# A change to a kernel

A Trainium2 kernel in raw Bass for eight cores. Each change is traced through the code before it is run; then its result is given, and at the end why.

## The inputs

From the reference program:

~~~python
D_MODEL = 1024
BATCH = 8
SEQ = 4096
DEPTH = 1
DEC_BATCH = 8
DEC_SEQ = 64
CHUNK = 64
HEAD_DIM = 64
SSM_WIDTH = D_MODEL // 2
SSM_HEADS = SSM_WIDTH // HEAD_DIM
SSM_GROUPS = 2
D_STATE = 128
CONV_W = 4
CONV_DIM = SSM_WIDTH + 2 * SSM_GROUPS * D_STATE
ATTN_WIDTH = D_MODEL - SSM_WIDTH
ATTN_HEADS = ATTN_WIDTH // HEAD_DIM
KV_HEADS = 2
Q_PER_KV = ATTN_HEADS // KV_HEADS
WINDOW = 128
WIN_CHUNKS = WINDOW // CHUNK
D_FF = 256 * math.ceil(8 * D_MODEL / (3 * 256))
IN_COLS = SSM_WIDTH + CONV_DIM + SSM_HEADS + ATTN_WIDTH + 2 * KV_HEADS * HEAD_DIM
V_COL_START = IN_COLS - KV_HEADS * HEAD_DIM
LN_EPS = 1e-5
RMS_EPS = 1e-5
DEEPNORM_ALPHA = (2.0 * DEPTH) ** 0.25
DEEPNORM_BETA = (8.0 * DEPTH) ** -0.25
def setup_inputs(seed: int = 0) -> dict:
    key = jax.random.key(seed)
    ks = jax.random.split(key, 24)
    f32 = jnp.float32
    def nrm(k, shape, scale):
        return scale * jax.random.normal(k, shape, f32)
    x_prompt = nrm(ks[0], (BATCH, SEQ, D_MODEL), 1.0)
    x_sample = nrm(ks[1], (DEC_BATCH, DEC_SEQ, D_MODEL), 1.0)
    state_conv = nrm(ks[2], (DEPTH, DEC_BATCH, CONV_W - 1, CONV_DIM), 1.0)
    state_ssm = nrm(ks[3], (DEPTH, DEC_BATCH, SSM_HEADS, HEAD_DIM, D_STATE), 0.1)
    cache_k = nrm(ks[4], (DEPTH, DEC_BATCH, WINDOW, KV_HEADS, HEAD_DIM), 1.0)
    cache_v = nrm(ks[5], (DEPTH, DEC_BATCH, WINDOW, KV_HEADS, HEAD_DIM), 1.0)
    w_in = nrm(ks[6], (DEPTH, D_MODEL, IN_COLS), D_MODEL ** -0.5)
    w_in = w_in * jnp.where(jnp.arange(IN_COLS) >= V_COL_START, DEEPNORM_BETA, 1.0).astype(f32)
    conv_w = nrm(ks[7], (DEPTH, CONV_W, CONV_DIM), CONV_W ** -0.5)
    conv_b = nrm(ks[8], (DEPTH, CONV_DIM), 0.01)
    dt0 = jnp.exp(jax.random.uniform(ks[9], (DEPTH, SSM_HEADS), f32, math.log(1e-3), math.log(1e-1)))
    dt_bias = dt0 + jnp.log(-jnp.expm1(-dt0))
    a_log = jnp.log(jax.random.uniform(ks[10], (DEPTH, SSM_HEADS), f32, 1.0, 16.0))
    d_skip = 1.0 + nrm(ks[11], (DEPTH, SSM_HEADS), 0.1)
    ssm_norm_w = 1.0 + nrm(ks[12], (DEPTH, SSM_WIDTH), 0.02)
    attn_sinks = nrm(ks[13], (DEPTH, ATTN_HEADS), 0.5)
    w_out = nrm(ks[14], (DEPTH, D_MODEL, D_MODEL), DEEPNORM_BETA * D_MODEL ** -0.5)
    ln1_g = 1.0 + nrm(ks[15], (DEPTH, D_MODEL), 0.02)
    ln1_b = nrm(ks[16], (DEPTH, D_MODEL), 0.02)
    w_gate = nrm(ks[17], (DEPTH, D_MODEL, D_FF), D_MODEL ** -0.5)
    w_up = nrm(ks[18], (DEPTH, D_MODEL, D_FF), D_MODEL ** -0.5)
    w_down = nrm(ks[19], (DEPTH, D_FF, D_MODEL), DEEPNORM_BETA * D_FF ** -0.5)
    ln2_g = 1.0 + nrm(ks[20], (DEPTH, D_MODEL), 0.02)
    ln2_b = nrm(ks[21], (DEPTH, D_MODEL), 0.02)
    return {'x_prompt': x_prompt, 'x_sample': x_sample, 'state_conv': state_conv, 'state_ssm': state_ssm,
            'cache_k': cache_k, 'cache_v': cache_v, 'w_in': w_in, 'conv_w': conv_w, 'conv_b': conv_b,
            'dt_bias': dt_bias, 'a_log': a_log, 'd_skip': d_skip, 'ssm_norm_w': ssm_norm_w,
            'attn_sinks': attn_sinks, 'w_out': w_out, 'ln1_g': ln1_g, 'ln1_b': ln1_b, 'w_gate': w_gate,
            'w_up': w_up, 'w_down': w_down, 'ln2_g': ln2_g, 'ln2_b': ln2_b}
~~~

## The kernel

This version passes the check below. Parts that the changes do not touch are left out, as marked.

~~~python
import numpy as np
import ml_dtypes
from contextlib import ExitStack
import concourse.bass as bass
import concourse.mybir as mybir
from concourse.bass_utils import run_bass_kernel_spmd
F32 = mybir.dt.float32
BF16 = mybir.dt.bfloat16
F32R = mybir.dt.float32r
AF = mybir.ActivationFunctionType
ALU = mybir.AluOpType
ALPHA = 2.0 ** 0.25
LN_EPS = 1e-5
RMS_EPS = 1e-5
IDF, TRI, MST, ONE, CW, CBI, DTB, ALOG, SNK, TOKM, MHALF = 0, 128, 256, 384, 512, 544, 552, 560, 568, 576, 577
G1C, B1C, DSK, WN, L1G, L1B, L2G, L2B, NCF = 584, 592, 600, 608, 1120, 2144, 3168, 4192, 5216
IDB, BIAS, NCB = 0, 128, 2176
NPC, RING = 43, 6
P_Z, P_Q, P_KV, P_X, P_G, P_D = 0, 2, 4, 5, 9, 31
def interleave(main, side, first=0):
    out, n, done = [], len(main) - first, 0
    for k, item in enumerate(main):
        out.append(item)
        if k >= first:
            due = len(side) * (k - first + 1) // n
            out += side[done:due]
            done = due
    return out + side[done:]
def build(NP=32):
    nc = bass.Bass("TRN2", target_bir_lowering=False)
    TALL = NP * 128
    NT = NP // 4 + 1
    LAST = NT - 1
    NB = [1] + [4] * (NP // 4)
    def g0(t):
        return 4 * t - 3 if t else 0
    def row0(t, b):
        return (4 * (t - 1) + b) * 128
    def din(name, shape, dt=F32):
        return nc.dram_tensor(name, shape, dt, kind="ExternalInput").ap()
    def dout(name, shape, dt=F32):
        return nc.dram_tensor(name, shape, dt, kind="ExternalOutput").ap()
# ... lines 43 to 47 left out
    cf_d = din("cf", [128, NCF])
# ... lines 49 to 63 left out
    wscr = nc.dram_tensor("wscr", [NPC, 128, 2048], BF16, kind="Internal").ap()
    wscr_v = [wscr[i].rearrange("p (k c) -> p k c", c=256) for i in range(NPC)]
    es = ExitStack()
    with es:
        def sb(name, shape, dt=F32):
            return es.enter_context(nc.sbuf_tensor("sb_" + name, shape, dt))
        def sem(name):
            return es.enter_context(nc.semaphore(name))
        cf = sb("cf", [128, NCF])
# ... lines 73 to 76 left out
        slots = [sb(f"slot{i}", [128, 8, 256], BF16) for i in range(RING)]
# ... lines 78 to 80 left out
        xb = hT[:].rearrange("p a b -> p (a b)").rearrange("p (b c) -> p b c", b=4)
# ... lines 82 to 88 left out
        def sample(*dims):
            n, o = int(np.prod(dims)), taken[0]
            taken[0] += n
            ap = free_b[:, o:o + n]
            return ap if len(dims) == 1 else ap.rearrange("p (a b) -> p a b", b=dims[1])
        decay_s = sample(2048).bitcast(F32).rearrange("p (h l) -> p h l", h=8)
        MT_s, xT_s, UPP_s, UQ_s = sample(8, 128), sample(8, 128), sample(8, 128), sample(4, 128)
# ... lines 96 to 99 left out
        UPP = sb("up", [128, 8, 512], BF16)
        UQ = sb("uq", [128, 4, 512], BF16)
        UZ = sb("uz", [128, 4, 512], BF16)
# ... lines 103 to 105 left out
        MT = [pre_ld[:, 1024 + 512 * i:1536 + 512 * i].bitcast(BF16).rearrange("p (h l) -> p h l", h=8)
              for i in range(2)]
        L_t = sb("L", [128, 8, 128])
        L = L_t[:]
# ... lines 110 to 117 left out
        halo = sb("halo", [128, 8, 3], BF16)
        halo_s = sb("halo_s", [128, 8, 3])
        S = sb("S", [128, 512])
        Sbf = sb("Sb", [128, 512], BF16)
        F1 = [sb(f"F1{i}", [128, 512]) for i in range(2)]
        acc = F1
# ... lines 124 to 128 left out
        PT = [xT[:, 2 * i:2 * i + 2, :] for i in range(2)]
# ... lines 130 to 142 left out
        def ln_small(k):
            return {n_: sb(f"{k}_{n_}", [128, w]) for n_, w in (("st", 12), ("mv", 2), ("ve", 1), ("rstd", 1), ("nmr", 1))}
        ln1 = [ln_small(f"l1{i}") for i in range(5)]
        ln2 = [ln_small(f"l2{i}") for i in range(5)]
        def ix(t, b):
            return b if t else 4
        def nd(t):
            return 5 if t == 1 else 4
        def rows(t, b):
            return hb[t % 2][b] if t else hbS
        def cols(b):
            return slice(b * 128, (b + 1) * 128)
        def x_of(t, kc, b):
            return xT[:, kc, cols(b)] if t else xT_s[:, kc, :]
        def up_of(t, c, b):
            return UPP[:, c, cols(b)] if t else UPP_s[:, c, :]
        def pre_of(t):
            return Upre if t else Upre_s
        def decay_of(t):
            return decay if t else decay_s
        def MT_of(t, par):
            return MT[par] if t else MT_s
        def e_of(t, k, b):
            n8 = nd(t if t else 1) * 8
            o = k * n8 + 8 * ix(t, b)
            return edt[:, o:o + 8]
        banks = [es.enter_context(nc.psum_tensor(f"bank{2 * i}", [128, 1024], F32)) for i in range(4)]
        def bank(k):
            return banks[k // 2][:, k % 2 * 512:(k % 2 + 1) * 512]
        def pair(k):
            return banks[k // 2][:]
        def cfc(off, n):
            return cf[:, off:off + n]
# ... lines 176 to 184 left out
            "pe_dn", "pe_ini", "pe_gus", "pe_hts"))
        act_ab, act_tap, act_silu, act_dt, act_edt, act_sb, act_sq, act_n1, act_n2, act_kvo = map(sem, (
            "act_ab", "act_tap", "act_silu", "act_dt", "act_edt", "act_sb", "act_sq", "act_n1", "act_n2", "act_kvo"))
        dve_init, dve_kvh, dve_hal, dve_halo, dve_cv, dve_dt, dve_dtA, dve_cum, dve_L, dve_xdt, dve_xdte, dve_MT = map(
            sem, ("dve_init", "dve_kvh", "dve_hal", "dve_halo", "dve_cv", "dve_dt", "dve_dtA", "dve_cum", "dve_L",
                  "dve_xdt", "dve_xdte", "dve_MT"))
        dve_S, dve_F1, dve_g, dve_gn, dve_den, dve_l1, dve_l2, dve_so, dve_hts, dve_zs = map(sem, (
            "dve_S", "dve_F1", "dve_g", "dve_gn", "dve_den", "dve_l1", "dve_l2", "dve_so", "dve_hts", "dve_zs"))
        pool_rms, pool_l1, pool_l2, pool_h, pool_y = map(sem, (
            "pool_rms", "pool_l1", "pool_l2", "pool_h", "pool_y"))
        d_cf, d_cb, d_halo, d_ini, d_out, d_tok, d_tail, d_so, d_wout, d_wdt = map(sem, (
            "d_cf", "d_cb", "d_halo", "d_ini", "d_out", "d_tok", "d_tail", "d_so", "d_wout", "d_wdt"))
        d_conv = [sem(f"d_conv{i}") for i in range(15)]
        d_first = [sem(f"d_first{i}") for i in range(P_G)]
        d_store = [sem(f"d_store{i}") for i in range(P_G)]
        d_xbs, d_xs, d_ys, d_rows = sem("d_xbs"), sem("d_xs"), sem("d_ys"), sem("d_rows")
# ... lines 201 to 204 left out
        def chunks(w):
            return 8 if w < P_D or (w - P_D) % 3 < 2 else 6
# ... lines 207 to 218 left out
                        if st == "st" and (tt, b) in ((0, 0), (LAST, 3)):
                            s_.append(("so", tt, 0))
                slots_.append(s_)
            return slots_
        def projections(t):
            out = [("kvh", t, 0)]
            tiles = [0, 1] if t == 1 else [t]
            for st, n in (("z", 2), ("q", 2), ("k", 1), ("v", 1), ("kvo", 1), ("hal", 1), ("x", 4)):
                for i in range(n):
                    out += [(st, u, i) for u in tiles if st != "kvo" or u in (0, LAST)]
                if st == "v":
                    out.append(("dt", t, 0))
            return out
        def norm2(t):
            return [(t, b) for b in range(4)] + ([(0, 0)] if t == 1 else [])
        ORDER = [("xb", 0, 0), ("xb", 1, 0), ("ini", 0, 0), ("xt", 0, 0)] + [("xt", 1, c) for c in range(4)]
        left = []
        for t in range(1, NT + 1):
            side = list(left)
            if t > 2:
                for n, (u, b) in enumerate(norm2(t - 2)):
                    side.insert(min(len(side), 2 * n + 1), ("la", u, b))
                side += [("lb", u, b) for u, b in norm2(t - 2)]
            if t > 1:
                side += [("ht", t - 1, c) for c in range(8)]
                if t == 2:
                    side += [("hts", 0, 0), ("ha", 0, 0)]
                side += [("ha", t - 1, 0)]
            proj = projections(t) if t < NT else []
            ORDER += interleave(proj, side, 1) if proj else side
            conv = []
            for u in ([0, 1] if t == 1 else [t] if t < NT else []):
                for c in range(9):
                    conv += [("cv", u, c)] if c < 8 else [("halo", u, 0)]
                    conv += [("cs", u, c - 1)] if c else []
            gu = [("gu", t - 1, i) for i in range(11)] if t > 1 else []
            ORDER += interleave(gu, conv) if gu else conv
            if t + 1 < NT:
                ORDER.append(("xb", t + 1, 0))
            dn = [("dn", t - 1, u) for u in range(4 * nd(t - 1))] if t > 1 else []
            xts = [("xt", t + 1, c) for c in range(4)] if t + 1 < NT else []
# ... lines 260 to 277 left out
            stage_count[item[0]] = stage_count.get(item[0], 0) + 1
            seq[item] = stage_count[item[0]]
        def no(st, t, i=0):
            return seq[(st, t, i)]
        LOADS, load_no, slot_sum = [], {}, []
        for it in range(1, NT + 1):
            for t, ws in ((it, range(P_G)), (it - 1, range(P_G, NPC))):
                if 1 <= t < NT:
                    for w in ws:
                        n = load_no[(t, w)] = len(LOADS)
                        LOADS.append((t, w))
                        slot_sum.append((slot_sum[n - RING] if n >= RING else 0) + 16 * (n >= P_G))
        def group(w):
            return ((w - P_G) // 2, 2) if w < P_D else (11 + (w - P_D) // 3, 3)
        def slot_of(t, w):
            return load_no[(max(t, 1), w)] % RING
        def piece_here(e, t, w):
            n = load_no[(max(t, 1), w)]
            if n < P_G:
                e.wait_ge(d_first[w], 16)
            else:
                e.wait_ge(d_slot[n % RING], slot_sum[n])
        def used(t, w):
            if w < 2:
                return pe_z, no("z", t, w)
            if w < 4:
                return pe_q, 2 * no("q", t, w - 2)
            if w == P_KV:
                if t in (1, LAST):
                    return pe_kvo, 1 if t == 1 else 2
                return pe_v, no("v", t)
            if w < P_G:
                return (pe_tail, 4 + w - P_X + 1) if t == LAST else (pe_x, 2 * no("x", t, w - P_X))
            if w < P_D:
                i, up = (w - P_G) // 2, (w - P_G) % 2
                return (pe_gus, 2 * i + 1 + up) if t == 1 else (pe_gu, 4 * no("gu", t, i) - 1 + up)
            return pe_dn, no("dn", t, (w - P_D) // 3 * nd(t) + nd(t) - 1)
        def kbs(gb):
            return [1] if gb == 1 else [0, 1]
        HN, n = {}, 0
        for st, t, i in ORDER:
# ... lines 319 to 324 left out
        EV, BK = {}, {}
        def ev_part(key, less):
            return EV[key][0], EV[key][1] - less
        def sp_program():
            e = nc.sync
            e.dma_start(out=cb[:], in_=cb_d[:, :]).then_inc(d_cb, 16)
            e.dma_start(out=cf[:, 0:L1G], in_=cf_d[:, 0:L1G]).then_inc(d_cf, 16)
            e.dma_start(out=halo_s[:].rearrange("p a b -> p (a b)"), in_=halo_d[:, :]).then_inc(d_halo, 16)
            e.dma_start(out=kvtok[:, 0:128], in_=ck_d[:, :]).then_inc(d_ini, 16)
            e.dma_start(out=kvtok[:, 128:256], in_=cv_d[:, :]).then_inc(d_ini, 16)
            e.dma_start(out=sbuf_s[:], in_=sinit_d[:, :]).then_inc(d_ini, 16)
            def load(n):
                t, w = LOADS[n]
                e.wait_ge(*used(*LOADS[n - RING]))
                if w < P_G:
                    e.wait_ge(d_store[w], 16)
                elif t == 1:
                    e.wait_ge(d_conv[group(w)[0]], 16 * group(w)[1])
                nk = chunks(w)
                e.dma_start(out=slots[n % RING][:, 0:nk, :], in_=wscr_v[w][:, 0:nk, :]).then_inc(d_slot[n % RING], 16)
            def store(w):
                piece_here(e, 1, w)
                e.dma_start(out=wscr_v[w], in_=slots[w % RING][:]).then_inc(d_store[w], 16)
            def load_x(t):
                for b in range(4):
                    if t >= 3:
                        e.wait_ge(d_y[t % 2][b], 16 * ((t - 1) // 2))
                    r0 = row0(t, b)
                    e.dma_start(out=hb[t % 2][b][:], in_=x_d[r0:r0 + 128, :]).then_inc(d_x[b], 16)
            for w in range(P_G):
                store(w)
            e.dma_start(out=hbS[0:64, :], in_=xs_d[:, :]).then_inc(d_xs, 16)
            load_x(1)
            e.dma_start(out=cf[:, L1G:], in_=cf_d[:, L1G:]).then_inc(d_rows, 16)
            for n in range(P_G, len(LOADS)):
                t, w = LOADS[n]
                if w == P_D and t + 1 < NT:
                    load_x(t + 1)
                load(n)
            e.wait_ge(d_out, 16 * 2)
            e.wait_ge(d_tok, 16 * 4)
            e.wait_ge(d_tail, 16 * 2)
            e.wait_ge(d_so, 16 * 2)
            e.wait_ge(d_ys, 16)
            for j in range(2):
                for b in range(4):
                    e.wait_ge(d_y[j][b], 16 * len(range(2 - j, NT, 2)))
        def pool_program():
            e = nc.gpsimd
            def convert(w):
                n = chunks(w) * 256
                e.dma_start(out=wscr[w][:, 0:n], in_=wp_d[w][:, 0:n]).then_inc(d_conv[group(w)[0]], 16)
            def rsqrt(var, s, mine, n):
                e.tensor_scalar(out=s["ve"][:], in0=var, scalar1=LN_EPS, scalar2=None, op0=ALU.add).then_inc(mine, 1)
                e.wait_ge(mine, n + 1)
                e.tensor_tensor(out=s["rstd"][:], in0=s["ve"][:], in1=mhalf, op=ALU.pow).then_inc(mine, 1)
                e.wait_ge(mine, n + 2)
                e.tensor_scalar(out=s["nmr"][:], in0=s["mv"][:, 0:1], scalar1=s["rstd"][:], scalar2=-1.0, op0=ALU.mult,
                                op1=ALU.mult).then_inc(mine, 1)
            def affine(dst, gcol, bcol, mine, n):
                e.tensor_tensor(out=dst[:], in0=dst[:], in1=cfc(gcol, 1024), op=ALU.mult).then_inc(mine, 1)
                e.wait_ge(mine, n + 1)
                e.tensor_tensor(out=dst[:], in0=dst[:], in1=cfc(bcol, 1024), op=ALU.add).then_inc(mine, 1)
            def load_cast(w):
                n = load_no[(1, w)]
                if n >= RING:
                    e.wait_ge(*used(1, LOADS[n - RING][1]))
                    e.wait_ge(d_store[LOADS[n - RING][1]], 16)
                e.dma_start(out=slots[n % RING][:].rearrange("p k c -> p (k c)"), in_=wp_d[w]).then_inc(d_first[w], 16)
            def load_rows(t):
                for b in range(4):
                    r0 = row0(t, b)
                    e.dma_start(out=xb[:, b, :], in_=x_d[r0:r0 + 128, :]).then_inc(d_xb[b], 16)
            l1n, l2n, hn, yn = [0], [0], [0], [0]
            for st, t, i in ORDER:
                gb = g0(t) + i
                if st == "xb":
                    if t == 0:
                        e.dma_start(out=xb_s[0:64, :], in_=xs_d[:, :]).then_inc(d_xbs, 16)
                        load_cast(0)
                    else:
                        if t > 2:
                            e.wait_ge(pe_gu, 4 * no("gu", t - 2, 10))
                        if t != 2:
                            load_rows(t)
                        if t == 1:
                            for w in range(1, RING):
                                load_cast(w)
                            e.dma_start(out=wdt[:].rearrange("p k c -> p (k c)"), in_=w_dt_d[:, :]).then_inc(d_wdt, 16)
                            for w in range(RING, P_G):
                                load_cast(w)
                            e.dma_start(out=wout[:].rearrange("p k c -> p (k c)"), in_=w_out_d[:, :]).then_inc(d_wout, 16)
                            e.wait_ge(pe_xt, no("xt", 1, 3))
                            load_rows(2)
                            for w in range(P_G, NPC):
                                convert(w)
                elif st == "kvo":
                    e.wait_ge(act_kvo, no("kvo", t))
                    if t == 0:
                        e.dma_start(out=ks_d[0:64, :], in_=ck_d[64:128, :]).then_inc(d_out, 16)
                        e.dma_start(out=vs_d[0:64, :], in_=cv_d[64:128, :]).then_inc(d_out, 16)
                        e.dma_start(out=ks_d[64:128, :], in_=kvtok[0:64, 0:128]).then_inc(d_tok, 16)
                        e.dma_start(out=vs_d[64:128, :], in_=kvtok[0:64, 128:256]).then_inc(d_tok, 16)
# ... lines 428 to 438 left out
                elif st == "oa":
                    e.wait_ge(dve_l1, 3 * no("oa", t, i))
                    rsqrt(ln1[ix(t, i)]["mv"][:, 1:2], ln1[ix(t, i)], pool_l1, l1n[0])
                    l1n[0] += 3
                elif st == "ha":
                    e.wait_ge(*((pe_ht, no("ht", t, 7)) if t else (pe_hts, 1)))
                    if t == 0:
                        e.wait_ge(d_rows, 16)
                    for b in range(NB[t]):
                        affine(rows(t, b), L1G, L1B, pool_h, hn[0])
                        hn[0] += 2
                elif st == "la":
                    e.wait_ge(dve_l2, 3 * no("la", t, i))
                    rsqrt(ln2[ix(t, i)]["mv"][:, 1:2], ln2[ix(t, i)], pool_l2, l2n[0])
                    l2n[0] += 3
# ... lines 454 to 463 left out
        def pe_program():
            e = nc.tensor
            def claim(ks, key, n=1):
                for k in ks:
                    if released[k]:
                        e.wait_ge(*released[k])
                emptied[ks[0]] += n
                for k in ks:
                    released[k] = (evac[ks[0]], emptied[ks[0]])
                EV[key], BK[key] = released[ks[0]], ks[0]
                return ks[0]
            rot = {"dense": 0, "pair": 0, "ht": 0, "dn": 0, "gu": 0}
            def dense(key, n=1):
                rot["dense"] += 1
                return bank(claim([rot["dense"] % 4], key, n))
            def two(key, n=1, tail_=False):
                rot["pair"] += 1
                k = 2 + 2 * (rot["pair"] % 3) if not tail_ else 4 + 2 * (rot["pair"] % 2)
                return claim([k, k + 1], key, n)
            e.wait_ge(d_cb, 16)
            for st, t, i in ORDER:
                nb, gb = (NB[t] if t < NT else 0), g0(t) + i
                T, par = nb * 128, gb % 2
                if st == "xt":
                    k = two(("xt", t, i))
                    pt = bank(k).bitcast(BF16)
                    if t == 0:
                        e.wait_ge(d_xbs, 16)
                        e.wait_ge(dve_init, 1)
                        for c in range(8):
                            m = e.transpose(pt[:, cols(c)], xb_s[:, cols(c)], ident_b)
# ... lines 495 to 498 left out
                            for b in range(4):
                                m = e.transpose(pt[:, cols(4 * c + b)], xb[:, b, cols(2 * i + c)], ident_b)
                    m.then_inc(pe_xt, 1)
                elif st == "ini":
                    e.wait_ge(d_ini, 48)
                    e.wait_ge(d_cf, 16)
                    pt = bank(two(("ini", 0), 2))
                    e.transpose(pt[:, 0:128], kvtok[:, 0:128], ident_f).then_inc(pe_ini, 1)
                    pt = bank(two(("ini", 1), 2))
                    for c in range(4):
                        m = e.transpose(pt[:, cols(c)], sbuf_s[:, cols(c)], ident_f)
                    m.then_inc(pe_ini, 1)
                elif st == "z":
                    if i == 0:
                        for c in range(nb):
                            e.wait_ge(*EV[("xt", t, c)])
                    piece_here(e, t, P_Z + i)
                    sl = slots[slot_of(t, P_Z + i)]
                    for b in range(0, nb, 2):
                        pt = dense(("z", t, i, b))
                        for bb in range(b, min(b + 2, nb)):
                            for kc in range(8):
                                m = e.matmul(pt[:, (bb - b) * 256:(bb - b + 1) * 256], x_of(t, kc, bb), sl[:, kc, :],
                                             start=kc == 0, stop=kc == 7)
                        m.then_inc(pe_z if b + 2 >= nb else pe_zh, 1)
                elif st in ("q", "x"):
                    w = (P_Q if st == "q" else P_X) + i
                    piece_here(e, t, w)
                    sl = slots[slot_of(t, w)]
                    for cc in range(2):
                        pt = dense((st, t, 2 * i + cc))
                        for kc in range(8):
                            m = e.matmul(pt[:, 0:T], sl[:, kc, cols(cc)], xT[:, kc, :] if t else xT_s[:, kc, :],
                                         start=kc == 0, stop=kc == 7)
# ... lines 533 to 567 left out
                elif st == "dtb":
# ... lines 569 to 572 left out
                    e.matmul(bank(k)[:, 0:n8], tri_f, d2, start=True, stop=True)
                    e.matmul(bank(k)[:, n8:2 * n8], ones_f, d2, start=True, stop=True).then_inc(pe_cum, 1)
                elif st == "sc":
                    b, g = i // 2, i % 2
                    gb = g0(t) + b
                    if b == 0:
                        e.wait_ge(dve_kvh, t + 1)
                        e.wait_ge(*EV[("k", t)])
                        for f in (2, 3):
                            e.wait_ge(*EV[("q", t, f)])
                    k = two(("sc", t, i))
                    for kb in kbs(gb):
                        pt = bank(k + kb)
# ... lines 586 to 605 left out
                elif st == "fa":
                    if i == 0:
                        e.wait_ge(act_silu, no("cs", max(t, 1), 7))
                    k = two(("fa", t, i), 3)
                    for c in range(4):
# ... lines 611 to 624 left out
                elif st == "ya":
# ... lines 626 to 634 left out
                    else:
                        e.wait_ge(*EV[("ini", 1)])
                    for g in range(2):
                        m = e.matmul(bank(k + 1)[:, g * 256:(g + 1) * 256], up_of(t, 6 + g, i),
# ... lines 639 to 648 left out
                elif st == "so":
                    e.wait_ge(*EV[("st", t, nb - 1)])
                    k = two(("so", t))
                    for c in range(4):
# ... lines 653 to 716 left out
                elif st == "dn":
                    dq, b = i // nd(t), i % nd(t)
                    if i == 0:
                        e.wait_ge(*EV[("gu", t, 21, 1)])
                        if t == 1:
                            e.wait_ge(*EV[("gus", 10)])
# ... lines 723 to 734 left out
        def act_program():
# ... lines 736 to 739 left out
            for st, t, i in ORDER:
                nb, gb = (NB[t] if t < NT else 0), g0(t) + i
                T, par = nb * 128, gb % 2
                if st == "xt" and i % 2 == 0:
                    e.wait_ge(pe_xt, no("xt", t, i))
                    pt = bank(BK[("xt", t, i)]).bitcast(BF16)
                    if t == 0:
                        e.copy(out=xT_s[:].rearrange("p c t -> p (c t)"), in_=pt).then_inc(EV[("xt", t, i)][0], 1)
                    else:
                        e.copy(out=xT[:, 2 * i:2 * i + 2, :].rearrange("p c t -> p (c t)"), in_=pt).then_inc(
                            EV[("xt", t, i)][0], 1)
                elif st == "ini":
                    e.wait_ge(*ev_part(("ini", 1), 1))
                    e.copy(out=Sbf[:], in_=bank(BK[("ini", 1)])).then_inc(EV[("ini", 1)][0], 1)
                elif st == "z":
                    if i == 0 and t > 1:
                        e.wait_ge(dve_g, g0(t))
                    for b in range(0, nb, 2):
                        nn = min(2, nb - b)
# ... lines 759 to 770 left out
                elif st == "q":
                    e.wait_ge(pe_q, 2 * no("q", t, i) - 1)
                    e.copy(out=UQ[:, 2 * i, :] if t else UQ_s[:, 2 * i, :],
                           in_=bank(BK[("q", t, 2 * i)])[:, 0:T]).then_inc(EV[("q", t, 2 * i)][0], 1)
                elif st == "k":
                    e.wait_ge(pe_k, no("k", t))
                    e.wait_ge(dve_kvh, t + 1)
                    for g in range(2):
                        gs = slice(g * 64, (g + 1) * 64)
                        e.copy(out=kT[gs, g, 128:640] if t else kT_s[gs, g, 128:256],
                               in_=bank(BK[("k", t)])[gs, 0:T]).then_inc(EV[("k", t)][0], 1)
                elif st == "kvo":
                    if t:
                        e.wait_ge(d_tok, 32)
                    else:
                        e.wait_ge(dve_kvh, 1)
                    e.wait_ge(pe_kvo, no("kvo", t))
                    e.copy(out=kvtok[:], in_=bank(BK[("kvo", t)])[:, 0:256]).then_inc(EV[("kvo", t)][0], 1)
                    e.wait_ge(*EV[("kvo", t)])
                    e.nop().then_inc(act_kvo, 1)
                elif st == "x":
                    if i == 0:
# ... lines 793 to 796 left out
                    if t in (0, LAST):
                        p0, tl = (96, tail) if t else (32, tail_s)
                        if t and i == 0:
                            e.wait_ge(dve_g, g0(t))
                        e.wait_ge(pe_tail, (4 if t else 0) + i + 1)
                        e.copy(out=tl[p0:p0 + 32, i * 256:(i + 1) * 256],
                               in_=bank(BK[("tail", t, i)])[p0:p0 + 32, 0:256]).then_inc(EV[("tail", t, i)][0], 1)
                        if i == 3:
                            e.wait_ge(*EV[("tail", t, i)])
                            e.dma_start(out=(convp_d if t else convs_d)[:, :],
                                        in_=tl[125:128, :] if t else tl[61:64, :]).then_inc(d_tail, 16)
                elif st == "cv":
                    a = i % 2
                    if i >= 2:
                        e.wait_ge(act_silu, no("cs", t, i - 2))
                    elif t == 1:
                        e.wait_ge(act_silu, no("cs", 0, 6 + i))
                    elif t > 1 and i == 0:
                        e.wait_ge(dve_gn, 2 * g0(t))
                    e.wait_ge(*EV[("x", t, i)])
                    e.activation(out=acc[a][:, 0:T], in_=pre_of(t)[:, i, 0:T], func=AF.Identity,
                                 bias=cf[:, CBI + i:CBI + i + 1],
                                 scale=cf[:, CW + i * 4:CW + i * 4 + 1]).then_inc(act_tap, 1)
                elif st == "cs":
                    e.wait_ge(dve_cv, 3 * no("cv", t, i))
                    if i == 0 and t > 1:
                        e.wait_ge(pe_st, g0(t))
                    e.activation(out=UPP[:, i, :] if t else UPP_s[:, i, :], in_=acc[i % 2][:, 0:T],
                                 func=AF.Silu).then_inc(act_silu, 1)
                elif st == "dta":
                    n = no("dta", t)
                    e.wait_ge(dve_dt, 3 * n - 2)
                    e.activation(out=dtl[:, 0:nd(t), :], in_=dtw[:, 0:nd(t), :], func=AF.Exp,
                                 scale=-1.0).then_inc(act_dt, 1)
# ... lines 831 to 863 left out
                elif st == "st" and t or st == "so":
                    if st == "so":
                        e.wait_ge(dve_so, no("so", t))
                        e.dma_start(out=(ssmp_d if t else ssms_d)[:, :], in_=sbuf_s[:]).then_inc(d_so, 16)
                        if t:
# ... lines 869 to 871 left out
                    else:
                        e.wait_ge(dve_zs, 1)
                    e.wait_ge(pe_ya, gb + 1)
                    e.copy(out=Sbf[:], in_=S[:]).then_inc(act_sb, 1)
                elif st == "bb":
                    e.wait_ge(dve_g, gb + 1)
                    if gb > 1:
                        e.wait_ge(pool_rms, 2 * (gb - 1))
# ... lines 880 to 899 left out
                elif st == "gu":
                    for jj in range(2):
                        j = 2 * i + jj
                        e.wait_ge(pe_gu, 4 * no("gu", t, i) - 3 + 2 * jj)
                        if j >= 2:
                            e.wait_ge(*EV[("gu", t, j - 2, 1)])
                        else:
                            e.wait_ge(dve_g, g0(t + 1))
                            if t + 1 == LAST and j == 0:
                                e.wait_ge(d_tail, 32)
                        e.activation(out=sg[jj], in_=bank(BK[("gu", t, j, 0)]), func=AF.Silu).then_inc(
                            EV[("gu", t, j, 0)][0], 1)
                    if t == 1:
# ... lines 913 to 922 left out
        def dve_program():
# ... lines 924 to 934 left out
            e.memset(kT_s[:], 0.0)
            e.drain().then_inc(dve_init, 1)
            h3 = lambda x_: x_.rearrange("p (h d) -> p h d", h=8)
            l1n, l2n = [0], [0]
            def stats(src, s, mine, n):
                for hh in range(2):
                    e.bn_stats(out=s["st"][:, hh * 6:(hh + 1) * 6], in_=src[:, hh * 512:(hh + 1) * 512]).then_inc(mine, 1)
                e.wait_ge(mine, n + 2)
                e.bn_aggr(out=s["mv"][:], in_=s["st"][:]).then_inc(mine, 1)
            for st, t, i in ORDER:
                nb, gb = (NB[t] if t < NT else 0), g0(t) + i
                T, par = nb * 128, gb % 2
                if st == "xt" and i % 2 == 1:
                    e.wait_ge(pe_xt, no("xt", t, i))
                    e.tensor_copy(out=xT[:, 2 * i:2 * i + 2, :].rearrange("p c t -> p (c t)"),
                                  in_=bank(BK[("xt", t, i)]).bitcast(BF16)).then_inc(EV[("xt", t, i)][0], 1)
                elif st == "kvh":
                    if t > 1:
                        e.wait_ge(pe_pv, g0(t))
                        e.tensor_copy(out=kT[:, :, 0:128], in_=kT[:, :, 512:640])
                        e.tensor_copy(out=Vt[:, 0, :, 0:64], in_=Vt[:, 4, :, 0:64])
                    e.drain().then_inc(dve_kvh, 1)
                elif st == "ini":
                    e.wait_ge(pe_ini, 1)
                    for g in range(2):
                        gs = slice(g * 64, (g + 1) * 64)
                        e.tensor_copy(out=kT_s[gs, g, 0:128],
                                      in_=bank(BK[("ini", 0)])[gs, 0:128]).then_inc(EV[("ini", 0)][0], 1)
                    e.tensor_copy(out=Vt_s[:, 0, :, 0:64], in_=kvtok[:, 128:256].rearrange("p (g d) -> p g d", g=2))
                    e.wait_ge(pe_ini, 2)
                    e.tensor_copy(out=S[:], in_=bank(BK[("ini", 1)])).then_inc(EV[("ini", 1)][0], 1)
                    e.drain().then_inc(dve_kvh, 1)
                elif st == "q":
                    f = 2 * i + 1
                    e.wait_ge(pe_q, 2 * no("q", t, i))
                    e.tensor_copy(out=UQ[:, f, :] if t else UQ_s[:, f, :], in_=bank(BK[("q", t, f)])[:, 0:T]).then_inc(
                        EV[("q", t, f)][0], 1)
                elif st == "v":
# ... lines 973 to 976 left out
                elif st == "dt":
# ... lines 978 to 981 left out
                    e.tensor_tensor(out=dtpre[:, 0:n_, :],
                                    in0=bank(BK[("dt", t)])[:, 0:n_ * 8].rearrange("p (b h) -> p b h", h=8),
                                    in1=cfc(DTB, 8).unsqueeze(1).broadcast_to([128, n_, 8]),
                                    op=ALU.add).then_inc(EV[("dt", t)][0], 1)
                    e.wait_ge(*EV[("dt", t)])
                    e.scalar_tensor_tensor(out=dtw[:, 0:n_, :], in0=dtpre[:, 0:n_, :], scalar=-1.0,
                                           in1=dtpre[:, 0:n_, :], op0=ALU.mult, op1=ALU.max).then_inc(dve_dt, 1)
                elif st == "hal":
                    if t == 0:
                        e.wait_ge(d_halo, 16)
                    if t > 1:
                        e.wait_ge(pe_ya, g0(t))
                    e.tensor_copy(out=pre_of(t)[:, :, 0:3], in_=halo[:] if t else halo_s[:]).then_inc(dve_hal, 1)
                elif st == "x":
                    e.wait_ge(pe_x, 2 * no("x", t, i))
                    e.tensor_copy(out=pre_of(t)[:, 2 * i + 1, 3:3 + T],
                                  in_=bank(BK[("x", t, 2 * i + 1)])[:, 0:T]).then_inc(EV[("x", t, 2 * i + 1)][0], 1)
                elif st == "cv":
                    n, a = 3 * (no("cv", t, i) - 1), i % 2
                    e.wait_ge(act_tap, no("cv", t, i))
                    for k in range(1, 4):
                        if k > 1:
                            e.wait_ge(dve_cv, n + k - 1)
                        e.scalar_tensor_tensor(out=acc[a][:, 0:T], in0=pre_of(t)[:, i, k:k + T],
                                               scalar=cf[:, CW + i * 4 + k:CW + i * 4 + k + 1], in1=acc[a][:, 0:T],
                                               op0=ALU.mult, op1=ALU.add).then_inc(dve_cv, 1)
                elif st == "halo":
                    if 0 < t < LAST:
                        e.tensor_copy(out=halo[:], in_=Upre[:, :, T:T + 3]).then_inc(dve_halo, 1)
                    else:
                        e.nop().then_inc(dve_halo, 1)
# ... lines 1013 to 1096 left out
                    e.tensor_tensor(out=S[:], in0=bank(BK[("st", t, i)]), in1=S[:], op=ALU.add).then_inc(
                        EV[("st", t, i)][0], 1)
# ... lines 1099 to 1167 left out
                        e.tensor_tensor(out=act_b[:, j, :], in0=sg[jj], in1=bank(BK[("gu", t, j, 1)]),
                                        op=ALU.mult).then_inc(EV[("gu", t, j, 1)][0], 1)
# ... lines 1170 to 1195 left out
    cf = np.zeros((128, NCF), np.float32)
# ... lines 1197 to 1225 left out
    def cut(a):
        return a.reshape(-1, 128, 256).transpose(1, 0, 2).reshape(128, -1)
# ... lines 1228 to 1241 left out
_NC_CACHE = {}
def _run(NP, x_prompt, x_sample, state_conv, state_ssm, cache_k, cache_v, w_in, conv_w, conv_b, dt_bias,
# ... lines 1244 to 1246 left out
    cf, cb = _consts()
# ... lines 1248 to 1279 left out
    R = res.results
    def ssm(a):
        return np.asarray(a, f).reshape(128, 4, 128).transpose(1, 0, 2).reshape(8, 64, 128)
# ... lines 1283 to 1293 left out
def kernel(**inputs):
    inputs = {k: np.asarray(v) for k, v in inputs.items()}
    NP = inputs["x_prompt"].shape[1] // 128
    return _run(NP, **inputs)
~~~

## The check

Each version is built for the chip and then run in the instruction-level simulator with its race detector on. The run must end, and the outputs must be finite and agree with the reference within bounds. A version can fail by a data race, a semaphore race, a deadlock, NaN or inf, wrong values, a read of memory that it has not written, or a refusal by the build. The simulator fills memory that was never written with NaN and refuses most reads of bytes that still belong to an earlier tile. The race detector takes semaphore waits and drains, with what follows from them, as order. Queue order serves between TensorE's matmuls and transposes, except in the row-tile case below; on another engine it does not order a compute instruction's write after an earlier compute instruction's read, whatever the distance. It also counts as data races, when nothing orders them, two engines on one PSUM bank and 32-partition quadrant, reads included; two matmuls from different row tiles of one tiling mode into one bank and quadrant; and two Pool instructions in which different Q7 cores both read or both write the same 16 partitions, the cores being counted from each operand's start partition. A wait on an engine's compute instruction covers its earlier compute instructions. Most reads of SBUF or PSUM bytes last written under another tensor's name are refused, padding included.

## Change 1, to the kernel above

~~~diff
--- before.py
+++ after.py
@@ -17,6 +17,7 @@
 IDB, BIAS, NCB = 0, 128, 2176
 NPC, RING = 43, 6
 P_Z, P_Q, P_KV, P_X, P_G, P_D = 0, 2, 4, 5, 9, 31
+FIRST = (5, 6, 7, 8, 4, 2, 3, 0, 1)
 def interleave(main, side, first=0):
     out, n, done = [], len(main) - first, 0
     for k, item in enumerate(main):
@@ -222,16 +223,29 @@
             return slots_
         def projections(t):
             out = [("kvh", t, 0)]
-            tiles = [0, 1] if t == 1 else [t]
-            for st, n in (("z", 2), ("q", 2), ("k", 1), ("v", 1), ("kvo", 1), ("hal", 1), ("x", 4)):
+            for st, n in (("z", 2), ("q", 2), ("k", 1), ("v", 1), ("dt", 1), ("kvo", 1), ("hal", 1), ("x", 4)):
+                if st != "kvo" or t == LAST:
+                    out += [(st, t, i) for i in range(n)]
+            return out
+        def first_projections():
+            out = [("kvh", 1, 0), ("hal", 0, 0), ("hal", 1, 0)]
+            before_ = []
+            for i in range(4):
+                out += [("x", 0, i), ("x", 1, i)]
+                for u in (0, 1):
+                    for c in (2 * i, 2 * i + 1):
+                        out += [("cv", u, c)] + [("cs",) + p for p in before_]
+                        before_ = [(u, c)]
+            out += [("halo", 0, 0), ("halo", 1, 0)] + [("cs",) + p for p in before_]
+            for st, n in (("k", 1), ("v", 1), ("dt", 1), ("kvo", 1), ("q", 2), ("z", 2)):
                 for i in range(n):
-                    out += [(st, u, i) for u in tiles if st != "kvo" or u in (0, LAST)]
-                if st == "v":
-                    out.append(("dt", t, 0))
+                    out += [(st, u, i) for u in (0, 1) if (st, u) not in (("kvo", 1), ("dt", 0))]
+                if st == "kvo":
+                    out.append(("ini", 0, 0))
             return out
         def norm2(t):
             return [(t, b) for b in range(4)] + ([(0, 0)] if t == 1 else [])
-        ORDER = [("xb", 0, 0), ("xb", 1, 0), ("ini", 0, 0), ("xt", 0, 0)] + [("xt", 1, c) for c in range(4)]
+        ORDER = [("xb", 0, 0), ("xb", 1, 0), ("xt", 0, 0)] + [("xt", 1, c) for c in range(4)]
         left = []
         for t in range(1, NT + 1):
             side = list(left)
@@ -244,13 +258,13 @@
                 if t == 2:
                     side += [("hts", 0, 0), ("ha", 0, 0)]
                 side += [("ha", t - 1, 0)]
-            proj = projections(t) if t < NT else []
+            proj = first_projections() if t == 1 else projections(t) if t < NT else []
             ORDER += interleave(proj, side, 1) if proj else side
             conv = []
-            for u in ([0, 1] if t == 1 else [t] if t < NT else []):
+            if 1 < t < NT:
                 for c in range(9):
-                    conv += [("cv", u, c)] if c < 8 else [("halo", u, 0)]
-                    conv += [("cs", u, c - 1)] if c else []
+                    conv += [("cv", t, c)] if c < 8 else [("halo", t, 0)]
+                    conv += [("cs", t, c - 1)] if c else []
             gu = [("gu", t - 1, i) for i in range(11)] if t > 1 else []
             ORDER += interleave(gu, conv) if gu else conv
             if t + 1 < NT:
@@ -281,20 +295,20 @@
             return seq[(st, t, i)]
         LOADS, load_no, slot_sum = [], {}, []
         for it in range(1, NT + 1):
-            for t, ws in ((it, range(P_G)), (it - 1, range(P_G, NPC))):
+            for t, ws in ((it, range(P_G) if it > 1 else FIRST), (it - 1, range(P_G, NPC))):
                 if 1 <= t < NT:
                     for w in ws:
                         n = load_no[(t, w)] = len(LOADS)
                         LOADS.append((t, w))
-                        slot_sum.append((slot_sum[n - RING] if n >= RING else 0) + 16 * (n >= P_G))
+                        slot_sum.append((slot_sum[n - RING] if n >= RING else 0) + 16 * (n >= P_G + RING))
         def group(w):
             return ((w - P_G) // 2, 2) if w < P_D else (11 + (w - P_D) // 3, 3)
         def slot_of(t, w):
             return load_no[(max(t, 1), w)] % RING
         def piece_here(e, t, w):
             n = load_no[(max(t, 1), w)]
-            if n < P_G:
-                e.wait_ge(d_first[w], 16)
+            if n < P_G + RING:
+                e.wait_ge(d_first[w], 16 if n < P_G else 32)
             else:
                 e.wait_ge(d_slot[n % RING], slot_sum[n])
         def used(t, w):
@@ -344,20 +358,21 @@
                 e.dma_start(out=slots[n % RING][:, 0:nk, :], in_=wscr_v[w][:, 0:nk, :]).then_inc(d_slot[n % RING], 16)
             def store(w):
                 piece_here(e, 1, w)
-                e.dma_start(out=wscr_v[w], in_=slots[w % RING][:]).then_inc(d_store[w], 16)
+                e.dma_start(out=wscr_v[w], in_=slots[slot_of(1, w)][:]).then_inc(d_store[w], 16)
             def load_x(t):
                 for b in range(4):
                     if t >= 3:
                         e.wait_ge(d_y[t % 2][b], 16 * ((t - 1) // 2))
                     r0 = row0(t, b)
                     e.dma_start(out=hb[t % 2][b][:], in_=x_d[r0:r0 + 128, :]).then_inc(d_x[b], 16)
-            for w in range(P_G):
+            for w in FIRST:
                 store(w)
             e.dma_start(out=hbS[0:64, :], in_=xs_d[:, :]).then_inc(d_xs, 16)
             load_x(1)
-            e.dma_start(out=cf[:, L1G:], in_=cf_d[:, L1G:]).then_inc(d_rows, 16)
-            for n in range(P_G, len(LOADS)):
+            for n in range(P_G + RING, len(LOADS)):
                 t, w = LOADS[n]
+                if (t, w) == (1, P_G + 4):
+                    e.dma_start(out=cf[:, L1G:], in_=cf_d[:, L1G:]).then_inc(d_rows, 16)
                 if w == P_D and t + 1 < NT:
                     load_x(t + 1)
                 load(n)
@@ -391,6 +406,12 @@
                     e.wait_ge(*used(1, LOADS[n - RING][1]))
                     e.wait_ge(d_store[LOADS[n - RING][1]], 16)
                 e.dma_start(out=slots[n % RING][:].rearrange("p k c -> p (k c)"), in_=wp_d[w]).then_inc(d_first[w], 16)
+            def load_again(n):
+                w, old = LOADS[n][1], LOADS[n - RING][1]
+                e.wait_ge(*used(1, old))
+                e.wait_ge(d_store[old], 16)
+                e.wait_ge(d_store[w], 16)
+                e.dma_start(out=slots[n % RING][:], in_=wscr_v[w]).then_inc(d_first[w], 16)
             def load_rows(t):
                 for b in range(4):
                     r0 = row0(t, b)
@@ -401,23 +422,30 @@
                 if st == "xb":
                     if t == 0:
                         e.dma_start(out=xb_s[0:64, :], in_=xs_d[:, :]).then_inc(d_xbs, 16)
-                        load_cast(0)
+                        load_cast(FIRST[0])
                     else:
                         if t > 2:
                             e.wait_ge(pe_gu, 4 * no("gu", t - 2, 10))
                         if t != 2:
                             load_rows(t)
                         if t == 1:
-                            for w in range(1, RING):
+                            for w in FIRST[1:RING]:
                                 load_cast(w)
                             e.dma_start(out=wdt[:].rearrange("p k c -> p (k c)"), in_=w_dt_d[:, :]).then_inc(d_wdt, 16)
-                            for w in range(RING, P_G):
+                            for w in FIRST[RING:]:
                                 load_cast(w)
                             e.dma_start(out=wout[:].rearrange("p k c -> p (k c)"), in_=w_out_d[:, :]).then_inc(d_wout, 16)
                             e.wait_ge(pe_xt, no("xt", 1, 3))
                             load_rows(2)
-                            for w in range(P_G, NPC):
+                            for w in range(P_G, P_G + 10):
                                 convert(w)
+                            for n in range(P_G, P_G + RING):
+                                load_again(n)
+                            for w in range(P_G + 10, P_D):
+                                convert(w)
+                elif st == "gu" and t == 1:
+                    for w in range(P_D + i, P_D + i + 1) if i < 10 else range(P_D + 10, NPC):
+                        convert(w)
                 elif st == "kvo":
                     e.wait_ge(act_kvo, no("kvo", t))
                     if t == 0:
@@ -806,12 +834,11 @@
                             e.dma_start(out=(convp_d if t else convs_d)[:, :],
                                         in_=tl[125:128, :] if t else tl[61:64, :]).then_inc(d_tail, 16)
                 elif st == "cv":
-                    a = i % 2
-                    if i >= 2:
-                        e.wait_ge(act_silu, no("cs", t, i - 2))
-                    elif t == 1:
-                        e.wait_ge(act_silu, no("cs", 0, 6 + i))
-                    elif t > 1 and i == 0:
+                    n = no("cv", t, i)
+                    a = (n - 1) % 2
+                    if n > 2:
+                        e.wait_ge(act_silu, n - 2)
+                    if t > 1 and i == 0:
                         e.wait_ge(dve_gn, 2 * g0(t))
                     e.wait_ge(*EV[("x", t, i)])
                     e.activation(out=acc[a][:, 0:T], in_=pre_of(t)[:, i, 0:T], func=AF.Identity,
@@ -821,7 +848,7 @@
                     e.wait_ge(dve_cv, 3 * no("cv", t, i))
                     if i == 0 and t > 1:
                         e.wait_ge(pe_st, g0(t))
-                    e.activation(out=UPP[:, i, :] if t else UPP_s[:, i, :], in_=acc[i % 2][:, 0:T],
+                    e.activation(out=UPP[:, i, :] if t else UPP_s[:, i, :], in_=acc[(no("cs", t, i) - 1) % 2][:, 0:T],
                                  func=AF.Silu).then_inc(act_silu, 1)
                 elif st == "dta":
                     n = no("dta", t)
@@ -997,7 +1024,7 @@
                     e.tensor_copy(out=pre_of(t)[:, 2 * i + 1, 3:3 + T],
                                   in_=bank(BK[("x", t, 2 * i + 1)])[:, 0:T]).then_inc(EV[("x", t, 2 * i + 1)][0], 1)
                 elif st == "cv":
-                    n, a = 3 * (no("cv", t, i) - 1), i % 2
+                    n, a = 3 * (no("cv", t, i) - 1), (no("cv", t, i) - 1) % 2
                     e.wait_ge(act_tap, no("cv", t, i))
                     for k in range(1, 4):
                         if k > 1:
~~~

### Trace

1. Hunks in order.
 - `FIRST` gives the order of pieces 0..8 for tile 1.
 - `projections` now serves only t >= 2. `first_projections` builds tile 1: x with cv/cs first, then k, v, dt, kvo, `("ini", 0, 0)`, q, z.
 - `ORDER` loses the early `ini`. The conv list is kept for t > 1 only.
 - `LOADS`, `slot_sum` and `piece_here` treat n < 15 as loads counted on `d_first`.
 - SP: stores go in `FIRST` order from `slot_of(1, w)`, loads start at n = 15, and the `d_rows` load moves to piece 13.
 - Pool: `load_cast` in `FIRST` order, new `load_again` for n = 9..14, converts split and partly moved to `gu`.
 - ACT and DVE: `acc` parity and the `act_silu` wait follow the cv sequence number.

2. Load numbering. n = 0..8 are w = 5,6,7,8,4,2,3,0,1 in slots 0,1,2,3,4,5,0,1,2. n = 9..17 are tile 2's w = 0..8, and n = 18 is (1, 9). `store(w)` reads `slots[slot_of(1, w)]`: w = 0 has n = 7, slot 1, where `load_cast` put it. The two agree.

3. Does `load_again` overwrite a live slot? n = 9 writes slot 3, last held by w = 8. It waits `used(1, 8)`, which is `pe_x` at 2·8 = 16 (x order is (0,0),(1,0),...,(1,3), so (1,3) is number 8), and `d_store[8]`. n = 14 writes slot 2 after `pe_z` for (1,1), number 4, and `d_store[1]`. Tile 0's matmul with the piece comes before tile 1's in each pair, and the Trainium skill's TensorE page has matmuls complete in program order, so tile 1's count covers tile 0's. The DRAM read of `wscr_v[w]` follows `e.wait_ge(d_store[w], 16)`. Closed.

4. Can `d_first[w]` at 16 be met by the second load? The second load of w waits `d_store[w]`, whose store was issued after `piece_here(e, 1, w)` saw 16. The first 16 have therefore all arrived before the second load starts. Tile 2 waits 32. Closed. From n = 15, `slot_sum` is 0 + 16 per slot, matching SP's first `d_slot` increments.

5. Conv on `acc`. The cv sequence is (0,0),(0,1),(1,0),(1,1),(0,2)...; the cs sequence has the same order, one behind. cv n = 3 waits `act_silu` >= 1, and cs(0,0) stands before it on ACT. n = 5 waits 3, and cs(1,0) is before it. The last cs is (1,7), number 16, which `fa` awaits through `no("cs", 1, 7)`. Tile 2 starts at n = 17 with a = 0; its `dve_gn` wait stands on i == 0 and ACT's queue holds later cvs behind it. DVE uses the same parity. Closed.

6. Who raises `dve_kvh`, and in what order? Two places do: `kvh` by `e.drain().then_inc(dve_kvh, 1)`, and `ini` by the same line at its end. Before the change `ini` came first, so `ini` gave 1 and `kvh` of tile 1 gave 2. Now `kvh` (1) is the first item of `first_projections` and gives 1, while `ini` gives 2 and stands after `kvo`.

7. ACT's `k` waits `e.wait_ge(dve_kvh, t + 1)`. k(0) asks 1, which `kvh` supplies. k(1) asks 2, which only DVE's `ini` can supply, since the next `kvh` belongs to tile 2. DVE's `ini` starts with `e.wait_ge(pe_ini, 1)`, raised by PE's `ini`, which PE issues after k(0), k(1), v(0), v(1), dt(1), kvo(0).

8. Is `kvtok` overwritten by `kvo` before `ini` reads it? ACT's `kvo` asks only `dve_kvh` >= 1, which no longer names `ini`. But ACT's queue puts k(1) ahead of it, and that sequencer wait for 2 stands until DVE's `ini` drained. The overwrite is therefore ordered after the reads. The question becomes whether that wait can end.

9. Can PE reach `ini` while k(1) is not evacuated? `dense` takes `rot["dense"] % 4`, and `claim` waits for the bank's former holder. The x stage claims two dense banks per item, 8 items, 16 claims; four tail claims, if dense, make 20. Either way k(0) gets bank 1 and k(1) bank 2. The PE lines of k, v, dt, kvo and tail are left out, but each of k, v, dt and kvo has an evacuation entry or bank key read elsewhere. With one dense claim each: v(0) bank 3, v(1) bank 0, dt bank 1, kvo bank 2. kvo's claim of bank 2 then waits for `EV[("k", 1)]`, which ACT's two copies of k(1) raise.

10. The circle: PE at kvo(0) waits for ACT's k(1) copies. ACT at k(1) waits for `dve_kvh` 2. DVE at `ini` waits for `pe_ini` 1. PE's `ini` is behind kvo(0). No other engine raises any of these.

11. Would another bank choice in the unseen lines escape? `two` takes pairs 2, 4, 6 in rotation. xt used rotations 1..5 (4, 6, 2, 4, 6), so with no other pair claim `ini` 0 is rotation 6, pair 2, banks 2 and 3: again k(1)'s bank. If dt claimed a pair, it would take pair 2 itself and block there. If the four tails took pairs, all-dense k, v, dt, kvo still meet at bank 2. An escape needs kvo off bank 2 and both ini pairs off pair 2, which the likely layouts do not give.

12. Remaining places. Pool's `load_again` at n = 10 needs `pe_kvo` 1, so Pool stalls too in this circle, as a consequence. `d_rows` is issued before the load of piece 13, behind x(2,1) through `used`. Pool's `ha` waits for it; PE's x path shows no wait on `pool_h`, so no second circle appears in the printed lines. Converts 9..30 are issued before `gu`, and groups 31 onwards during `gu` of tile 1, ahead of `dn`. No further fault shows.

13. Weighing. The slot, semaphore and `acc` rework closes. Moving `ini` behind k leaves the wait for `dve_kvh` 2 at k(1) dependent on an instruction behind PE's kvo, whose bank is most likely k(1)'s. That order is fixed in the queues, so the stall would come on every schedule. The forecast is a deadlock early in tile 1; what remains uncertain is the bank choice in the left-out PE lines.

Verdict before the run: it deadlocks (chance of passing: 9 in 100).

### Result

The version failed with a data race.

~~~text
RaceCondition: Single-core race (core 0)
READ(sb_xT) without proper synchronization with prior op WRITE(sb_xT) which is Activation instruction #5, but this READ is only synchronized with Activation instructions through #4.
Prior Instruction I-15284 : ACT TensorCopy out=[dt.bfloat16@sb_xT_set+2048:[[4096, 128], [1, 1024]]] in=[dt.bfloat16@bank4_set:[[2048, 128], [1, 1024]]]  update:S[bank4_emptied]++1
Current Instruction I-138 :  PE Matmult out=[dt.float32@bank0_set:[[1024, 128], [1, 512]]] in=[dt.bfloat16@sb_xT_set+2048:[[4096, 128], [1, 512]], dt.bfloat16@sb_slot0_set+1024:[[2048, 128], [1, 128]]] start_tensor_calc=False stop_tensor_calc=False tile_size=(128, 128) tile_position=(0, 0) 
~~~

## Trying a fix

The message has PE matmul I-138 reading `xT` at element 2048, chunk kc = 4, into bank 0 from slot 0: `("x", 1, 0)`. ACT's copy I-15284 of `("xt", 1, 2)` writes it as instruction 5, and PE has synchronized only through 4. Only PE's `z` waits for `EV[("xt", t, c)]`; `first_projections` puts `x` first. Claiming bank 2 covers `("xt", 1, 1)`, while nothing covers 2 and 3. The `x` branch must take those waits at its first item. Bank 0 here means one likely dense tail claim, so steps 9 and 10's circle over bank 2 likely stands behind this race. `ini` belongs before `k`, still behind the convolution. Since `kvh` now raises `dve_kvh` to 1, `kvo` and `sc` of tile 0 must ask 2 to cover `ini`.

~~~diff
--- before.py
+++ after.py
@@ -237,10 +237,8 @@
                         out += [("cv", u, c)] + [("cs",) + p for p in before_]
                         before_ = [(u, c)]
-            out += [("halo", 0, 0), ("halo", 1, 0)] + [("cs",) + p for p in before_]
+            out += [("halo", 0, 0), ("halo", 1, 0)] + [("cs",) + p for p in before_] + [("ini", 0, 0)]
             for st, n in (("k", 1), ("v", 1), ("dt", 1), ("kvo", 1), ("q", 2), ("z", 2)):
                 for i in range(n):
                     out += [(st, u, i) for u in (0, 1) if (st, u) not in (("kvo", 1), ("dt", 0))]
-                if st == "kvo":
-                    out.append(("ini", 0, 0))
             return out
         def norm2(t):
@@ -551,4 +549,7 @@
                         m.then_inc(pe_z if b + 2 >= nb else pe_zh, 1)
                 elif st in ("q", "x"):
+                    if st == "x" and i == 0:
+                        for c in range(nb):
+                            e.wait_ge(*EV[("xt", t, c)])
                     w = (P_Q if st == "q" else P_X) + i
                     piece_here(e, t, w)
@@ -605,5 +606,5 @@
                     gb = g0(t) + b
                     if b == 0:
-                        e.wait_ge(dve_kvh, t + 1)
+                        e.wait_ge(dve_kvh, max(t, 1) + 1)
                         e.wait_ge(*EV[("k", t)])
                         for f in (2, 3):
@@ -812,5 +813,5 @@
                         e.wait_ge(d_tok, 32)
                     else:
-                        e.wait_ge(dve_kvh, 1)
+                        e.wait_ge(dve_kvh, 2)
                     e.wait_ge(pe_kvo, no("kvo", t))
                     e.copy(out=kvtok[:], in_=bank(BK[("kvo", t)])[:, 0:256]).then_inc(EV[("kvo", t)][0], 1)
~~~

PE now waits for every `xT` copy before its first `x` matmul of a tile. `ini` claims pairs 2 and 4 after the convolution, whose evacuations need neither `k` nor `kvo`, so `dve_kvh` reaches 2 before ACT's `k(1)` needs anything from a later PE item. The risk is in left-out lines that relied on `z` or `ini` coming before `x`, such as a constant load's wait or an aliased buffer. That leaves a pass likely but open. Chance of passing: 70 in 100.

The patched version passed the check.

The run confirms that the added waits in `x` cure the race; the patched version was not run on a chip. The circle was never met, and its banks rest on left-out lines. Moving `ini` ahead of `k` gives up its place behind `kvo`, but it stays behind the convolution. "must ask 2" is false for `kvo`: ACT's k(1), ahead in the queue, already waits for 2. It is false for `sc` of tile 0 too: its printed wait for `EV[("q", t, f)]` with f = 3 is met by a DVE copy that stands behind DVE's `ini`, and a wait on an engine's compute instruction covers its earlier compute instructions. No run tested the `ini`, `kvo` or `sc` hunks alone.

## Why change 1 failed

The rule comes from the check: a read on one engine of what another engine wrote needs a wait, or what follows from one. Before the change `z` came first in tile 1, and its wait `for c in range(nb): e.wait_ge(*EV[("xt", t, c)])` stood ahead of every later projection in PE's queue. The Trainium skill's architecture page calls unsynchronised access to the same memory by independent engines a real hazard, so a chip could read stale `xT`.

The trace in hindsight. No step visited the operand `xT[:, kc, :]` in PE's `x` branch. Step 1 recorded that x now comes first, yet step 12 ended "No further fault shows", although nothing had checked that x's inputs were still ordered. Step 11's own rotation, 4, 6, 2, 4, 6, shows that the last pairs 4 and 6 have no later pair claim before x(1,0).

Steps 7 to 11 describe a circle whose semaphore waits are printed but whose banks rest partly on left-out PE lines. It is a likely second fault, not met in a run, because the race came first. Step 13 was wrong to forecast that the deadlock would be the result. The patched version lacks the circle: `ini` stands before `k`, so the count of 2 that k(1) asks for no longer depends on a PE item behind `kvo`.

Step 12's "groups 31 onwards" means pieces.

To carry over. When stages are reordered and a shared wait sits in the stage that used to run first, list every operand of the new first stage and find the wait that orders its last writer. Count only the bank claims made before that read.
